# A change to a kernel

A Trainium2 kernel in raw Bass. Each change is traced through the code before it is run; then its result is given, and at the end why.

## The inputs

From the reference program:

~~~python
D_MODEL = 1024
BATCH = 1
SEQ = 256
DEPTH = 2
ATTN_HEADS = 8
HEAD_DIM = 64
ATTN_WIDTH = ATTN_HEADS * HEAD_DIM
LRU_BLOCKS = 8
LRU_BLOCK_W = 64
LRU_WIDTH = LRU_BLOCKS * LRU_BLOCK_W
MIX_WIDTH = ATTN_WIDTH + LRU_WIDTH
IN_COLS = 3 * ATTN_WIDTH + 2 * LRU_WIDTH
DILATED_PAIRS = ((128, 1), (512, 4), (2048, 16))
Q_BLOCK = 128
ROT_DIM = HEAD_DIM // 4
ROPE_THETA = 500000.0
ATTN_SCALE = 1.0 / math.sqrt(HEAD_DIM)
NEG_INF = -1e30
CONV_W = 4
LRU_C = 8.0
D_FF = 3584
N_EXPERTS = 8
TOP_K = 2
N_DENSE = (DEPTH + 1) // 2
N_MOE = DEPTH // 2
RMS_EPS = 1e-6
kernel_name = "hymba_dilated_rglru_moe_trunk"
_drawn_inputs = setup_inputs
def setup_inputs(seed: int = 0) -> dict:
    key = jax.random.key(seed)
    ks = jax.random.split(key, 26)
    f32 = jnp.float32
    def nrm(k, shape, fan_in):
        return jax.random.normal(k, shape, f32) * (fan_in ** -0.5)
    def gain(k, shape):
        return 1.0 + 0.02 * jax.random.normal(k, shape, f32)
    x = jax.random.normal(ks[0], (BATCH, SEQ, D_MODEL), f32)
    offset = jax.random.randint(ks[1], (BATCH, 1), 0, 4096, dtype=jnp.int32)
    positions = (offset + jnp.arange(SEQ, dtype=jnp.int32)[None, :]).astype(jnp.int32)
    u = jax.random.uniform(ks[2], (DEPTH, LRU_WIDTH), f32, 0.9, 0.999)
    a0 = u ** (1.0 / LRU_C)
    lru_lambda = jnp.log(a0) - jnp.log1p(-a0)
    return {
        "x": x,
        "positions": positions,
        "pre_mix_g": gain(ks[3], (DEPTH, D_MODEL)),
        "w_in": nrm(ks[4], (DEPTH, D_MODEL, IN_COLS), D_MODEL),
        "conv_w": nrm(ks[5], (DEPTH, CONV_W, LRU_WIDTH), CONV_W),
        "conv_b": 0.02 * jax.random.normal(ks[6], (DEPTH, LRU_WIDTH), f32),
        "w_rgate": nrm(ks[7], (DEPTH, LRU_BLOCKS, LRU_BLOCK_W, LRU_BLOCK_W), LRU_BLOCK_W),
        "b_rgate": 0.02 * jax.random.normal(ks[8], (DEPTH, LRU_WIDTH), f32),
        "w_igate": nrm(ks[9], (DEPTH, LRU_BLOCKS, LRU_BLOCK_W, LRU_BLOCK_W), LRU_BLOCK_W),
        "b_igate": 0.02 * jax.random.normal(ks[10], (DEPTH, LRU_WIDTH), f32),
        "lru_lambda": lru_lambda,
        "attn_out_g": gain(ks[11], (DEPTH, ATTN_WIDTH)),
        "lru_out_g": gain(ks[12], (DEPTH, LRU_WIDTH)),
        "w_out": nrm(ks[13], (DEPTH, MIX_WIDTH, D_MODEL), MIX_WIDTH),
        "post_mix_g": gain(ks[14], (DEPTH, D_MODEL)),
        "pre_ffn_g": gain(ks[15], (DEPTH, D_MODEL)),
        "post_ffn_g": gain(ks[16], (DEPTH, D_MODEL)),
        "dense_w_gate": nrm(ks[17], (N_DENSE, D_MODEL, D_FF), D_MODEL),
        "dense_w_up": nrm(ks[18], (N_DENSE, D_MODEL, D_FF), D_MODEL),
        "dense_w_down": nrm(ks[19], (N_DENSE, D_FF, D_MODEL), D_FF),
        "router_w": nrm(ks[20], (N_MOE, D_MODEL, N_EXPERTS), D_MODEL),
        "moe_w_gate": nrm(ks[21], (N_MOE, N_EXPERTS, D_MODEL, D_FF), D_MODEL),
        "moe_w_up": nrm(ks[22], (N_MOE, N_EXPERTS, D_MODEL, D_FF), D_MODEL),
        "moe_w_down": nrm(ks[23], (N_MOE, N_EXPERTS, D_FF, D_MODEL), D_FF),
    }
def setup_inputs(seed=0):
    import zlib
    import numpy as np
    out = dict(_drawn_inputs(seed))
    spreads = {}
    factors = {'b_rgate': 8.0, 'b_igate': 8.0}
    for name, (base, spread) in spreads.items():
        noise = np.random.default_rng([zlib.crc32(name.encode()), seed]).standard_normal(out[name].shape)
        drawn = base * np.exp(spread * noise) if base else spread * noise
        out[name] = __import__('jax').numpy.asarray(drawn.astype(out[name].dtype))
    for name, factor in factors.items():
        out[name] = (out[name] * factor).astype(out[name].dtype)
    return out
~~~

## The kernel

This version passes the check below. Parts that the changes do not touch are left out, as marked.

~~~python
from contextlib import ExitStack
import math
import numpy as np
import concourse.bass as bass
from concourse import mybir
F32 = mybir.dt.float32
F32R = mybir.dt.float32r
I32 = mybir.dt.int32
ALU = mybir.AluOpType
ACT = mybir.ActivationFunctionType
AX_X = mybir.AxisListType.X
P = 128
T = 256
TT = T // P
D = 1024
DK = D // P
LAYERS = 2
HEADS, DH = 8, 64
AW = HEADS * DH
LW = 512
LJ = LW // P
ROT = DH // 4
HALF = ROT // 2
TAPS = 4
FF = 3584
EXPERTS = 8
EPS = 1e-6
NEG = -1e30
SCALE = 1.0 / math.sqrt(DH)
UCOLS = 2048
HCOLS = UCOLS // 2
RING = 7
AHEAD = 7
FC = UCOLS // DK
NCH = FF // FC
FPC = FC // P
EC = 512
ENC = FF // EC
ETC = EC // P
C = 128
NCHUNK = -(-T // C)
NCAND = (NCHUNK - 1) * EXPERTS
NEXTRA = (2 * T - 1) // C
NITEM = EXPERTS + NEXTRA
IN_ORDER = [6, 7, 8, 9, 0, 1, 2, 3, 4, 5]
OUT_ORDER = [2, 3, 0, 1]
def dense_units():
    order = [("gate", 0), ("up", 0)]
    for c in range(1, NCH):
        order += [("gate", c), ("up", c), ("down", c - 1)]
    return order + [("down", NCH - 1)]
def expert_units():
    def two(kind, c):
        return [(kind, c, 0), (kind, c, 1)]
    order = two("gate", 0) + two("up", 0)
    for c in range(1, ENC):
        order += two("gate", c) + two("up", c) + two("down", c - 1)
    return order + two("down", ENC - 1)
DENSE_UNITS = dense_units()
EXPERT_UNITS = expert_units()
NEU = len(EXPERT_UNITS)
PRE = []
# ... lines 63 to 67 left out
NPRE = len(PRE)
assert NEU % RING == 0 and (2 * NEU) % AHEAD == 0
PRE_AT = {u: n for n, u in enumerate(PRE)}
PARAM_COLS = [("conv_w", LAYERS * LJ * TAPS),
# ... lines 72 to 74 left out
CONST_COLS = [("ident", P), ("tri", P), ("iota", P), ("mask", T), ("inv_freq", HALF),
              ("first", EXPERTS), ("chunk0", NCAND), ("cand_e", NCAND), ("nth", NEXTRA)]
def columns(table):
    at, out = 0, {}
    for name, n in table:
        out[name] = (at, at + n)
        at += n
    return out, at
PAR, NPAR = columns(PARAM_COLS)
CON, NCON = columns(CONST_COLS)
# ... lines 85 to 87 left out
    def put(name, v):
        a, b = CON[name]
        c[:, a:b] = v
# ... lines 91 to 103 left out
PRE_MIX, ATTN, POST_MIX, PRE_FFN, POST_FFN = range(5)
def stat(layer, which, tt):
    return (layer * 5 + which) * TT + tt
def build(nc, x, positions, consts, params, gains, gate_blocks, in_units, out_units,
          dense_gate, dense_up, dense_down, moe_gate, moe_up, moe_down, out):
    with ExitStack() as ctx:
        def sb(name, shape, dt=F32):
            return ctx.enter_context(nc.sbuf_tensor(name, shape, dt))
        def sem(name):
            return ctx.enter_context(nc.semaphore(name))
# ... lines 114 to 116 left out
        xs = sb("xs", [P, TT, D])
        hn = sb("hn", [P, TT, D])
        hT_hi = sb("hT_hi", [P, DK, T], F32R)
        hT_lo = sb("hT_lo", [P, DK, T], F32R)
        gain = sb("gain", [P, 3, D])
# ... lines 122 to 145 left out
        rstd = sb("rstd", [P, 10 * LAYERS])
# ... lines 147 to 161 left out
        def flat(t):
            return t[:, :, :].rearrange("p a b -> p (a b)")
        v_at = hn[:, :, 0:AW]
# ... lines 165 to 177 left out
        y_sum = qk
        q_hi, k_hi = act_hi, act_lo
        q_lo, k_lo = hT_lo[:, 0:LJ, :], hT_hi[:, 0:LJ, :]
        psum = ctx.enter_context(nc.psum_tensor("psum", [P, 8, 512], F32))
        ps = [psum[:, i, :] for i in range(8)]
        NORM_BANKS = (0, 1, 6, 7)
        def cc(name, a=None, b=None):
            lo, hi = CON[name]
            return con[:, lo + (a or 0):(lo + b) if b is not None else hi]
        def pc(name, i):
            lo, _ = PAR[name]
            return par[:, lo + i:lo + i + 1]
        ident = cc("ident")
# ... lines 191 to 200 left out
        half_done = sem("half_done")
# ... lines 202 to 205 left out
        hn_ready = sem("hn_ready")
# ... lines 207 to 230 left out
        v_evac = sem("v_evac")
# ... lines 232 to 248 left out
        silu_ready = sem("silu_ready")
# ... lines 250 to 266 left out
        tok_hi_ready = sem("tok_hi_ready")
        tok_ready = sem("tok_ready")
        ye_ready = sem("ye_ready")
        comb_ready = sem("comb_ready")
# ... lines 271 to 275 left out
        def _(sync):
            sync.dma_start(xs[:, 0, :], x[0]).then_inc(x_loaded[0], 16)
            sync.dma_start(xs[:, 1, :], x[1]).then_inc(x_loaded[1], 16)
            sync.dma_start(gain[:, 0, :], gains[0:1].partition_broadcast(P)).then_inc(pre_gain_loaded, 16)
            sync.dma_start(con[:, :], consts).then_inc(consts_loaded, 16)
            sync.dma_start(par[:, :], params).then_inc(params_loaded, 16)
# ... lines 282 to 293 left out
            def item_loads(item, expert, units=EXPERT_UNITS):
                for n, (kind, c, i) in enumerate(units):
                    sync.wait_ge(lo_ready, item * (2 * NEU) + 2 * (NPRE + n - RING + 1))
                    sync.dma_start(ring[:, (NPRE + n) % RING, :],
                                   source_e[kind][expert, 2 * c + i]).then_inc(unit_loaded[(NPRE + n) % RING], 16)
# ... lines 299 to 307 left out
            for tt in range(TT):
                sync.wait_ge(x_updated, TT * (2 * LAYERS - 1) + tt + 1)
                sync.dma_start(out[tt], xs[:, tt, :]).then_inc(stored, 16)
            sync.wait_ge(stored, 16 * TT)
        @block.gpsimd
# ... lines 313 to 328 left out
        def _(pe):
            def product(dst, stationary, moving, start, stop):
                s_hi, s_lo = stationary
                m_hi, m_lo = moving
                pe.matmul(dst, s_hi, m_hi, start=start, stop=False)
                pe.matmul(dst, s_hi, m_lo, start=False, stop=False)
                return pe.matmul(dst, s_lo, m_hi, start=False, stop=stop)
            def half_at(h):
                return w_hi[:, h % AHEAD, :], w_lo[:, h % AHEAD, :]
            def cols(w, lo, n, width):
                return lambda k: tuple(v[:, k * width + lo:k * width + lo + n] for v in w)
            def hT(k, a=0, b=T):
                return hT_hi[:, k, a:b], hT_lo[:, k, a:b]
            def norm_transposes(layer, which):
                n = 2 * layer + (which == PRE_FFN)
                if n == 0:
                    pe.wait_ge(consts_loaded, 16)
                for tt in range(TT):
                    pe.wait_ge(hn_ready, TT * n + tt + 1)
                    for b, bank in enumerate(NORM_BANKS):
                        for k in (2 * b, 2 * b + 1):
                            mm = pe.transpose(ps[bank][:, (k % 2) * T + tt * P:(k % 2) * T + tt * P + P],
                                              hn[:, tt, k * P:(k + 1) * P], ident)
                        if tt == TT - 1:
                            mm.then_inc(norm_tr, 1)
            def norm_wait(layer, which, s):
                pe.wait_ge(hT_ready, 4 * (2 * layer + (which == PRE_FFN)) + 2 * (s + 1))
            def channels(n, bank, layer=None):
                for s in range(2):
                    if layer is not None:
                        norm_wait(layer, PRE_MIX, s)
                    pe.wait_ge(lo_ready, 2 * n + s + 1)
                    for j in range(2):
                        w = cols(half_at(2 * n + s), j * P, P, FC)
                        for k in range(4):
                            mm = product(ps[bank + j][:, 0:T], w(k), hT(4 * s + k),
                                         start=(s == 0 and k == 0), stop=(s == 1 and k == 3))
                    mm.then_inc(half_done, 1)
            def tokens(n, bank, at, halves=(0, 1)):
                for s in halves:
                    pe.wait_ge(lo_ready, 2 * n + s + 1)
                    w = cols(half_at(2 * n + s), 0, FC, FC)
                    for tt in range(TT):
                        for k in range(4):
                            mm = product(ps[bank + tt][:, at * FC:(at + 1) * FC],
                                         hT(4 * s + k, tt * P, (tt + 1) * P), w(k),
                                         start=(s == 0 and k == 0), stop=(s == 1 and k == 3))
                    mm.then_inc(half_done, 1)
            def last_rows(n, stationary):
                pe.wait_ge(lo_ready, 2 * n + 2)
                for tt in range(TT):
                    for s in range(2):
                        for half in range(2):
                            w = cols(half_at(2 * n + s), half * 512, 512, D)(0)
                            mm = product(ps[2 + 2 * tt + half], stationary(s, tt), w, start=False, stop=(s == 1))
                        if tt == TT - 1:
                            mm.then_inc(half_done, 1)
                    if tt == 0:
                        mm.then_inc(tile0_done, 1)
# ... lines 388 to 426 left out
                def scores(h):
                    if h >= 2:
                        pe.wait_ge(masked_ready, HEADS * layer + h - 1)
                    lo = (h % 2) * DH
                    def q(a, b):
                        return q_hi[lo:lo + DH, h // 2, a:b], q_lo[lo:lo + DH, h // 2, a:b]
                    def k(a, b):
                        return k_hi[lo:lo + DH, h // 2, a:b], k_lo[lo:lo + DH, h // 2, a:b]
                    product(ps[h % 2][:, 0:P], q(0, P), k(0, P), start=True, stop=True)
                    product(ps[h % 2][:, P:3 * P], q(P, T), k(0, T), start=True, stop=True).then_inc(scores_ready, 1)
                def turn(h):
                    pe.wait_ge(probs_ready, HEADS * layer + h + 1)
                    if h >= 2:
                        pe.wait_ge(probsT_ready, HEADS * layer + h - 1)
                    for b in range(3):
                        mm = pe.transpose(ps[4 + h % 2][:, b * P:(b + 1) * P], probs[:, h % 2, b * P:(b + 1) * P], ident)
                    mm.then_inc(probs_tr, 1)
                def weigh(h):
                    pe.wait_ge(probsT_ready, HEADS * layer + h + 1)
                    if h == 0:
                        pe.wait_ge(v_evac, layer + 1)
                    d = slice(h * DH, (h + 1) * DH)
                    pT = probsT[:, h % 2, :]
                    pe.matmul(ps[6][:, d], pT[:, 0:P], v_at[:, 0, d], start=True, stop=True)
                    pe.matmul(ps[7][:, d], pT[:, P:2 * P], v_at[:, 0, d], start=True, stop=False)
                    pe.matmul(ps[7][:, d], pT[:, 2 * P:3 * P], v_at[:, 1, d],
                              start=False, stop=True).then_inc(pv_done, 1)
# ... lines 454 to 460 left out
                def project(n, s, k):
                    pe.wait_ge(lo_ready, 2 * n + s + 1)
                    for tt in range(TT):
                        for half in range(2):
                            w = cols(half_at(2 * n + s), half * 512, 512, D)(0)
                            mm = product(ps[2 + 2 * tt + half], hT(k, tt * P, (tt + 1) * P), w,
                                         start=(k == LJ), stop=False)
                    mm.then_inc(half_done, 1)
# ... lines 469 to 484 left out
            def dense():
                norm_transposes(0, PRE_FFN)
                for n, (kind, c) in enumerate(DENSE_UNITS):
# ... lines 488 to 498 left out
                    for s in range(2):
# ... lines 500 to 510 left out
                        else:
                            at = T * (kind == "up")
                            for f in range(FPC):
                                w = cols(half_at(2 * n + s), f * P, P, FC)
                                for k in range(4):
                                    mm = product(ps[bank + f][:, at:at + T], w(k), hT(4 * s + k),
                                                 start=(s == 0 and k == 0), stop=(s == 1 and k == 3))
                        mm.then_inc(half_done, 1)
            mixer(0)
            dense()
# ... lines 521 to 537 left out
            pe.matmul(ps[4][:, 2 * EXPERTS:3 * EXPERTS], ones[:, :], mask_te[:, 0, :], start=True, stop=False)
            pe.matmul(ps[4][:, 2 * EXPERTS:3 * EXPERTS], ones[:, :], mask_te[:, 1, :],
                      start=False, stop=True).then_inc(slots_mm, 1)
            def gather(b):
                for k in range(4):
                    for tt in range(TT):
                        mm = pe.matmul(ps[b][:, k * C:(k + 1) * C],
                                       hn[:, tt, (4 * b + k) * P:(4 * b + k + 1) * P], pick[:, tt, :],
                                       start=(tt == 0), stop=(tt == TT - 1))
                mm.then_inc(gathered, 1)
            pe.wait_ge(pick_ready, 1)
            gather(0)
            gather(1)
            pe.wait_ge(routed, 1)
            extras = pe.value_load(extra_i[0:1, 0:1], min_val=0, max_val=NEXTRA)
            with pe.Fori(0, extras + EXPERTS) as item:
                def turn_prod(c):
                    pe.wait_ge(prod_ready, item * ENC + (NCH + c + 1))
                    for f in range(ETC):
                        mm = pe.transpose(ps[6][:, f * C:(f + 1) * C], prod[:, c % 2, f * P:(f + 1) * P], ident)
                    mm.then_inc(prod_tr, 1)
                for n, (kind, c, i) in enumerate(EXPERT_UNITS):
                    if (kind, c) == ("gate", 0):
                        pe.wait_ge(tok_ready, item * 2 + (i + 1))
                    if (kind, c, i) == ("gate", 1, 0):
                        pe.wait_ge(comb_added, item * 4 + 1)
                    if (kind, c, i) == ("up", c, 0) and c >= 1:
                        turn_prod(c - 1)
                    if (kind, c, i) == ("down", ENC - 2, 1):
                        pe.wait_ge(silu_ready, item * ENC + (NCH + ENC))
                        pe.wait_ge(pick_ready, item + 2)
                        gather(0)
                        turn_prod(ENC - 1)
                    if kind == "down" and i == 0:
                        pe.wait_ge(act_ready, item * ENC + (NCH + c + 1))
                    for s in range(2):
                        h = 2 * (NPRE + n) + s
                        pe.wait_ge(lo_ready, item * (2 * NEU) + (h + 1))
                        if kind == "down":
                            f = 2 * i + s
# ... lines 578 to 582 left out
                        else:
                            w = cols(half_at(h), 0, EC, EC)
                            for k in range(2):
                                kk = 4 * i + 2 * s + k
                                mm = product(ps[2 * (c % 2) + (kind == "up")], hT(kk, 0, C), w(k),
                                             start=(kk == 0), stop=(kk == DK - 1))
                        mm.then_inc(half_done, 1)
                    if (kind, c, i) == ("down", 0, 1):
                        pe.wait_ge(pick_g_ready, item + 1)
                        for tt in range(TT):
                            mm = pe.transpose(ps[7][:, tt * P:(tt + 1) * P], pick_g[:, tt, :], ident)
                        mm.then_inc(pick_tr, 1)
                gather(1)
                pe.wait_ge(pick_gT_ready, item + 1)
                pe.wait_ge(ye_ready, item + 1)
                for o, bank in enumerate((2, 3, 6, 7)):
                    tt, half = o // 2, o % 2
                    pe.matmul(ps[bank], pick_gT[:, tt * P:(tt + 1) * P],
                              ye[:, half * 512:(half + 1) * 512], start=True, stop=True).then_inc(comb_ready, 1)
        @block.scalar
        def _(act):
            act.dma_start(pos_i[:, :], positions).then_inc(pos_loaded, 16)
            def load_layer(layer):
                if layer == 0:
                    act.wait_ge(cleared, 2)
                else:
                    act.wait_ge(gates_mm, LJ * layer)
                act.dma_start(gain[:, 1:3, :], gains[LAYERS * 2 + 2 * layer:LAYERS * 2 + 2 * layer + 2]
                              .partition_broadcast(P)).then_inc(gain_loaded, 16)
                for h in range(2):
                    act.dma_start(blocks[h * 64:(h + 1) * 64, :, :, h * 64:(h + 1) * 64],
                                  gate_blocks[layer, h]).then_inc(blocks_loaded[h], 16)
            def load_pre_gain(n):
                act.wait_ge(hn_ready, TT * n)
                act.dma_start(gain[:, 0, :], gains[n:n + 1].partition_broadcast(P)).then_inc(pre_gain_loaded, 16)
            split_next = [0]
            def split_hi(h, item=None):
                n = h // 2
                loaded, done = 16 * (n // RING + 1), h - AHEAD + 1
                if item is not None:
                    loaded, done = item * (16 * NEU // RING) + loaded, item * (2 * NEU) + done
                if h % 2 == 0:
                    act.wait_ge(unit_loaded[n % RING], loaded)
                if h >= AHEAD:
                    act.wait_ge(half_done, done)
                act.activation(w_hi[:, h % AHEAD, :], ring[:, n % RING, (h % 2) * HCOLS:(h % 2 + 1) * HCOLS],
                               ACT.Copy).then_inc(hi_ready, 1)
            def keep_up(units, halves=AHEAD):
                while split_next[0] < 2 * units + halves:
                    split_hi(split_next[0])
                    split_next[0] += 1
            def sumsq(r, rows):
                if r >= 1:
                    act.wait_ge(sumsq_ready, r)
                act.activation(junk[:, 0:rows.free_size()], rows, ACT.Square,
                               accum_out=ssq[:, r:r + 1]).then_inc(sumsq_ready, 1)
            def sumsq_x(layer, which):
                for tt in range(TT):
                    s = 2 * layer + (which == PRE_FFN)
                    if s == 0:
                        act.wait_ge(x_loaded[tt], 16)
                    else:
                        act.wait_ge(x_updated, TT * (s - 1) + tt + 1)
                    sumsq(stat(layer, which, tt), xs[:, tt, :])
            def tokens_of(tt):
                return psum[:, 2 + 2 * tt:4 + 2 * tt, :].rearrange("p a b -> p (a b)")
            def norm_hi(layer, which):
                n = 2 * layer + (which == PRE_FFN)
                for b, bank in enumerate(NORM_BANKS):
                    if n == 0 and b == 2:
                        keep_up(0, 1)
                    act.wait_ge(norm_tr, 4 * n + b + 1)
                    act.activation(hT_hi[:, 2 * b:2 * b + 2, :], ps[bank].rearrange("p (a t) -> p a t", a=2),
                                   ACT.Copy).then_inc(hT_hi_ready, 1)
            def small_functions():
                act.wait_ge(params_loaded, 16)
                a, b = PAR["router_w"]
                act.activation(rw_hi[:, :, :], par[:, a:b].rearrange("p (k e) -> p k e", k=DK),
                               ACT.Copy).then_inc(rw_hi_ready, 1)
                act.wait_ge(angles_ready, 1)
                act.activation(cs[:, :, :, :], small[:, 2:4, :, :], ACT.Sin).then_inc(cs_ready, 1)
                act.wait_ge(explam_ready, 1)
                act.activation(sp[:, 1, :], sp[:, 0, :], ACT.Exp, scale=-1.0).then_inc(explam_ready, 1)
            sumsq_x(0, PRE_MIX)
            def mixer(layer):
# ... lines 668 to 674 left out
                for i in range(2):
                    act.wait_ge(half_done, 2 * (first + i + 1))
                    act.activation(u_pad[:, 2 * i:2 * i + 2, TAPS - 1:], psum[:, 2 * i:2 * i + 2, 0:T],
                                   ACT.Copy).then_inc(u_evac, 1)
                    keep_up(first + i + 1)
                for i in range(2):
                    act.wait_ge(half_done, 2 * (first + i + 3))
                    act.activation(lru_g[:, 2 * i:2 * i + 2, :], psum[:, 4 + 2 * i:6 + 2 * i, 0:T],
                                   ACT.Gelu_apprx_tanh).then_inc(gelu_ready, 1)
# ... lines 684 to 709 left out
                               scale=1.0 / LW).then_inc(rmsR_ready, 1)
                for i, (bank, hi) in enumerate(((4, q_hi), (6, k_hi))):
                    act.wait_ge(qk_tr, 4 * layer + 2 * (i + 1))
                    act.activation(hi[:, :, :],
                                   psum[:, bank:bank + 2, :].rearrange("p b (a t) -> p (b a) t", a=2),
                                   ACT.Copy).then_inc(qkT_hi_ready, 1)
                act.wait_ge(half_done, 2 * (first + 10))
                act.activation(v_at, psum[:, 2:4, :], ACT.Copy).then_inc(v_evac, 1)
                for h in range(HEADS):
                    if h == 5:
                        act.wait_ge(mixR_f32, layer + 1)
                        act.activation(hT_hi[:, LJ:DK, :], lru_y[:, :, :], ACT.Copy).then_inc(mixR_hi, 1)
                    act.wait_ge(masked_ready, HEADS * layer + h + 1)
                    for tt, c in enumerate((slice(0, P), slice(P, 3 * P))):
                        ins = act.activation(probs[:, h % 2, c], masked[:, h % 2, c], ACT.Exp, scale=SCALE,
                                             bias=negmax[:, h % 2, 2 + tt:3 + tt], accum_out=den[:, h, tt:tt + 1])
                    ins.then_inc(probs_ready, 1)
                for tt in range(TT):
                    act.wait_ge(o_ready, TT * layer + tt + 1)
                    sumsq(stat(layer, ATTN, tt), o_at[:, tt, :])
                keep_up(first + 10)
                keep_up(first + 11)
                for b in range(2):
                    act.wait_ge(o_tr, 2 * layer + b + 1)
# ... lines 734 to 740 left out
                sumsq(stat(layer, POST_MIX, 0), tokens_of(0))
                act.wait_ge(half_done, 2 * (first + 14))
                sumsq(stat(layer, POST_MIX, 1), tokens_of(1))
                sumsq_x(layer, PRE_FFN)
# ... lines 745 to 750 left out
            for n, (kind, c) in enumerate(DENSE_UNITS):
                if kind == "up":
                    act.wait_ge(half_done, 2 * (n0 + n + 1))
                    bank = (0, 6)[c % 2]
                    act.activation(silu[:, c % 2, :].rearrange("p (f t) -> p f t", f=FPC), psum[:, bank:bank + 2, 0:T],
                                   ACT.Silu).then_inc(silu_ready, 1)
                if n + 1 < len(DENSE_UNITS):
                    keep_up(n0 + n + 1)
                if kind == "up":
                    act.wait_ge(prod_ready, c + 1)
                    act.activation(act_hi[:, FPC * (c % 2):FPC * (c % 2 + 1), :],
                                   prod[:, c % 2, :].rearrange("p (f t) -> p f t", f=FPC),
                                   ACT.Copy).then_inc(act_hi_ready, 1)
            act.wait_ge(tile0_done, 2)
            sumsq(stat(0, POST_FFN, 0), tokens_of(0))
            act.wait_ge(half_done, 2 * (n0 + len(DENSE_UNITS)))
            sumsq(stat(0, POST_FFN, 1), tokens_of(1))
            sumsq_x(1, PRE_MIX)
            mixer(1)
            act.wait_ge(top_diff, 1)
            act.activation(top[:, 3, :], top[:, 2, :], ACT.Exp).then_inc(exp_diff, 1)
            def tok_hi(first, banks=(0, 1)):
                for b in banks:
                    act.wait_ge(gathered, first + (b + 1))
                    act.activation(hT_hi[:, 4 * b:4 * b + 4, 0:C], ps[b].rearrange("p (k c) -> p k c", k=4),
                                   ACT.Copy).then_inc(tok_hi_ready, 1)
            tok_hi(0)
            act.wait_ge(routed, 1)
            extras = act.value_load(extra_i[0:1, 0:1], min_val=0, max_val=NEXTRA)
            with act.Fori(0, extras + EXPERTS) as item:
                def turned_hi(c):
                    act.wait_ge(prod_tr, item * ENC + (c + 1))
                    act.activation(act_hi[:, :, (c % 2) * P:(c % 2 + 1) * P], ps[6].rearrange("p (f c) -> p f c", f=ETC),
                                   ACT.Copy).then_inc(act_hi_ready, 1)
                for n, (kind, c, i) in enumerate(EXPERT_UNITS):
                    if kind == "up" and i == 1:
                        act.wait_ge(half_done, item * (2 * NEU) + 2 * (NPRE + n + 1))
                        act.activation(silu[:, c % 2, :], ps[2 * (c % 2)], ACT.Silu).then_inc(silu_ready, 1)
                    if kind == "gate" and i == 1 and c >= 1:
                        turned_hi(c - 1)
                    if (kind, c, i) == ("down", ENC - 2, 0):
                        turned_hi(ENC - 1)
                    if (kind, c, i) == ("down", ENC - 1, 0):
                        tok_hi(item * 2 + 2, (0,))
                    if (kind, c, i) == ("down", 0, 1):
                        act.wait_ge(pick_tr, item + 1)
                        act.activation(pick_gT, ps[7][:, 0:T], ACT.Copy).then_inc(pick_gT_ready, 1)
                    if (kind, c, i) == ("down", ENC - 1, 1):
                        act.wait_ge(half_done, item * (2 * NEU) + 2 * (NPRE + NEU))
                        act.activation(ye, psum[:, 4:6, :].rearrange("p a b -> p (a b)"),
                                       ACT.Copy).then_inc(ye_ready, 1)
                    for s in range(2):
                        split_hi(2 * (NPRE + n) + s + AHEAD, item)
                tok_hi(item * 2 + 2, (1,))
            for tt in range(TT):
                act.wait_ge(comb_added, (extras + EXPERTS) * 4 + (2 * tt - 1))
                sumsq(stat(1, POST_FFN, tt), y_sum[:, tt, :])
        @block.vector
        def _(dve):
            links = [0]
            def link(ins):
                links[0] += 1
                ins.then_inc(dve_chain, 1)
                dve.wait_ge(dve_chain, links[0])
            split_next = [0]
            def split_lo(h, item=None):
                ready = h + 1 if item is None else item * (2 * NEU) + (h + 1)
                dve.wait_ge(hi_ready, ready)
                dve.tensor_tensor(w_lo[:, h % AHEAD, :],
                                  ring[:, (h // 2) % RING, (h % 2) * HCOLS:(h % 2 + 1) * HCOLS],
                                  w_hi[:, h % AHEAD, :].bitcast(F32), ALU.subtract).then_inc(lo_ready, 1)
            def keep_up(units, halves=AHEAD):
                while split_next[0] < 2 * units + halves:
                    split_lo(split_next[0])
                    split_next[0] += 1
            def minus(dst, value, hi):
                return dve.tensor_tensor(dst, value, hi.bitcast(F32), ALU.subtract)
            dve.memset(ones[:, :], 1.0).then_inc(cleared, 1)
# ... lines 829 to 854 left out
            def router_lo():
                dve.wait_ge(rw_hi_ready, 1)
                a, b = PAR["router_w"]
                minus(rw_lo[:, :, :], par[:, a:b].rearrange("p (k e) -> p k e", k=DK), rw_hi[:, :, :])
            la, lb = PAR["lru_lambda"]
            lam = par[:, la:lb]
            def softplus_start():
                dve.wait_ge(params_loaded, 16)
                dve.scalar_tensor_tensor(out=sp[:, 0, :], in0=lam, scalar=-1.0, in1=lam, op0=ALU.mult,
                                         op1=ALU.max).then_inc(explam_ready, 1)
# ... lines 865 to 881 left out
            def normalise(layer, which):
                n = 2 * layer + (which == PRE_FFN)
                dve.wait_ge(pre_gain_loaded, 16 * (n + 1))
                for tt in range(TT):
                    r = stat(layer, which, tt)
                    dve.wait_ge(rstd_ready, r + 1)
                    dve.scalar_tensor_tensor(out=hn[:, tt, :], in0=xs[:, tt, :], scalar=rstd[:, r:r + 1],
                                             in1=gain[:, 0, :], op0=ALU.mult, op1=ALU.mult).then_inc(hn_ready, 1)
                for b, bank in enumerate(NORM_BANKS):
                    if n == 0 and b == 2:
                        keep_up(0, 1)
                    dve.wait_ge(hT_hi_ready, 4 * n + b + 1)
                    minus(hT_lo[:, 2 * b:2 * b + 2, :], ps[bank].rearrange("p (a t) -> p a t", a=2),
                          hT_hi[:, 2 * b:2 * b + 2, :]).then_inc(hT_ready, 1)
            def post_norm(layer, which, src):
                dve.wait_ge(gain_loaded, 16 * (layer + 1))
                g = 1 + (which == POST_FFN)
                for tt in range(TT):
                    r = stat(layer, which, tt)
                    if src is from_banks:
                        dve.wait_ge(sumsq_ready, r + 1)
                    link(dve.tensor_tensor(hn[:, tt, :], src(tt), gain[:, g, :], ALU.mult))
                    dve.wait_ge(rstd_ready, r + 1)
                    dve.scalar_tensor_tensor(out=xs[:, tt, :], in0=hn[:, tt, :], scalar=rstd[:, r:r + 1],
                                             in1=xs[:, tt, :], op0=ALU.mult, op1=ALU.add).then_inc(x_updated, 1)
            def from_banks(tt):
                return psum[:, 2 + 2 * tt:4 + 2 * tt, :].rearrange("p a b -> p (a b)")
# ... lines 909 to 979 left out
                def mask_head(h):
                    dve.wait_ge(scores_ready, HEADS * layer + h + 1)
                    if h >= 2:
                        dve.wait_ge(probs_ready, HEADS * layer + h - 1)
                    dve.tensor_tensor_reduce(masked[:, h % 2, 0:P], ps[h % 2][:, 0:P], cc("mask", P, T), 1.0, 3 * NEG,
                                             ALU.add, ALU.max, negmax[:, h % 2, 0:1])
                    link(dve.tensor_tensor_reduce(masked[:, h % 2, P:3 * P], ps[h % 2][:, P:3 * P], cc("mask"), 1.0,
                                                  3 * NEG, ALU.add, ALU.max, negmax[:, h % 2, 1:2]))
                    dve.tensor_scalar(negmax[:, h % 2, 2:4], negmax[:, h % 2, 0:2], -SCALE, None,
                                      ALU.mult).then_inc(masked_ready, 1)
                def turned(h):
                    dve.wait_ge(probs_tr, HEADS * layer + h + 1)
                    if h >= 2:
                        dve.wait_ge(pv_done, HEADS * layer + h - 1)
                    dve.tensor_copy(probsT[:, h % 2, :], ps[4 + h % 2][:, 0:3 * P]).then_inc(probsT_ready, 1)
# ... lines 995 to 1045 left out
            for n, (kind, c) in enumerate(DENSE_UNITS):
                if kind == "up":
                    bank = (0, 6)[c % 2]
                    dve.wait_ge(silu_ready, c + 1)
                    two = [v[:, c % 2, :].rearrange("p (f t) -> p f t", f=FPC) for v in (prod, silu)]
                    dve.tensor_tensor(two[0], two[1], psum[:, bank:bank + 2, T:2 * T], ALU.mult).then_inc(prod_ready, 1)
                if n + 1 < len(DENSE_UNITS):
                    keep_up(n0 + n + 1)
                if kind == "up":
                    f = slice(FPC * (c % 2), FPC * (c % 2 + 1))
                    dve.wait_ge(act_hi_ready, c + 1)
                    minus(act_lo[:, f, :], two[0], act_hi[:, f, :]).then_inc(act_ready, 1)
            post_norm(0, POST_FFN, from_banks)
            dve.wait_ge(x_updated, TT * 2)
# ... lines 1060 to 1066 left out
            def col(i):
                return top[:, i, :].unsqueeze(2).to_broadcast([P, TT, EXPERTS])
            first = cc("first").unsqueeze(1).to_broadcast([P, TT, EXPERTS])
            def one_hot(logits, best, dst):
                link(dve.tensor_reduce(top[:, best, :], logits, AX_X, ALU.max))
                link(dve.tensor_tensor(lg[:, 4, :, :], logits, col(best), ALU.is_equal))
                link(dve.tensor_tensor(lg[:, 4, :, :], lg[:, 4, :, :], first, ALU.mult))
                link(dve.tensor_reduce(top[:, 4, :], lg[:, 4, :, :], AX_X, ALU.max))
                link(dve.tensor_tensor(dst, lg[:, 4, :, :], col(4), ALU.is_equal))
# ... lines 1076 to 1088 left out
            def one_hots(dst, item, gated, done):
                for tt in range(TT):
                    g = item_gate[:, tt, bass.ds(item, 1)] if gated else None
                    ins = dve.tensor_scalar(dst[:, tt, :], cc("iota", 0, C), item_slot[:, tt, bass.ds(item, 1)], g,
                                            ALU.is_equal, *([ALU.mult] if gated else []))
                ins.then_inc(done, 1)
            one_hots(pick, 0, False, pick_ready)
            def tok_lo(first, banks=(0, 1)):
                for b in banks:
                    dve.wait_ge(tok_hi_ready, first + (b + 1))
                    minus(hT_lo[:, 4 * b:4 * b + 4, 0:C], ps[b].rearrange("p (k c) -> p k c", k=4),
                          hT_hi[:, 4 * b:4 * b + 4, 0:C]).then_inc(tok_ready, 1)
            def by_chunk(v):
                return v.rearrange("p (m e) -> p m e", e=EXPERTS)
            chunks = [P, NCHUNK - 1, EXPERTS]
            link(dve.tensor_tensor(by_chunk(cand[:, 0, :]), cnt[:, :].unsqueeze(1).to_broadcast(chunks),
                                   by_chunk(cc("chunk0")), ALU.is_gt))
# ... lines 1106 to 1139 left out
            with dve.Fori(0, extras + EXPERTS) as item:
                def turned_lo(c):
                    dve.wait_ge(act_hi_ready, item * ENC + (NCH + c + 1))
                    minus(act_lo[:, :, (c % 2) * P:(c % 2 + 1) * P], ps[6].rearrange("p (f c) -> p f c", f=ETC),
                          act_hi[:, :, (c % 2) * P:(c % 2 + 1) * P]).then_inc(act_ready, 1)
                for n, (kind, c, i) in enumerate(EXPERT_UNITS):
                    if kind == "up" and i == 1:
                        dve.wait_ge(silu_ready, item * ENC + (NCH + c + 1))
                        dve.tensor_tensor(prod[:, c % 2, :], silu[:, c % 2, :], ps[2 * (c % 2) + 1],
                                          ALU.mult).then_inc(prod_ready, 1)
                    if kind == "gate" and i == 1 and c >= 1:
                        turned_lo(c - 1)
                    if (kind, c, i) == ("gate", 1, 0):
                        dve.wait_ge(gathered, item * 2 + 2)
                        one_hots(pick_g, item, True, pick_g_ready)
                    if (kind, c, i) == ("gate", 3, 0):
                        one_hots(pick, item + 1, False, pick_ready)
                    if (kind, c, i) == ("down", ENC - 2, 0):
                        turned_lo(ENC - 1)
                    if (kind, c, i) == ("down", ENC - 1, 0):
                        tok_lo(item * 2 + 2, (0,))
                    for s in range(2):
                        split_lo(2 * (NPRE + n) + s + AHEAD, item)
                tok_lo(item * 2 + 2, (1,))
                for o, bank in enumerate((2, 3, 6, 7)):
                    tt, half = o // 2, o % 2
                    dst = y_sum[:, tt, half * 512:(half + 1) * 512]
                    dve.wait_ge(comb_ready, item * 4 + (o + 1))
                    dve.tensor_tensor(dst, dst, ps[bank], ALU.add).then_inc(comb_added, 1)
            dve.wait_ge(comb_added, (extras + EXPERTS) * 4 + 1)
            post_norm(1, POST_FFN, lambda tt: y_sum[:, tt, :])
def kernel(**inputs):
# ... lines 1172 to 1175 left out
    def per_partition(v, pieces):
        return v.reshape(LAYERS, pieces, P).transpose(2, 0, 1).reshape(P, LAYERS * pieces)
# ... lines 1178 to 1181 left out
    def columns_in_units(w):
        n, _, cols = w.shape
        return keep(w.reshape(n, DK, P, cols // FC, FC).transpose(0, 3, 2, 1, 4).reshape(n, cols // FC, P, UCOLS))
    def rows_in_units(w):
        n, rows, _ = w.shape
        return keep(w.reshape(n, rows // 256, 2, P, D).transpose(0, 1, 3, 2, 4).reshape(n, rows // 256, P, UCOLS))
    def columns_in_half_units(w):
        n, _, cols = w.shape
        w = w.reshape(n, 2, 4, P, cols // EC, EC).transpose(0, 4, 1, 3, 2, 5)
        return keep(w.reshape(n, 2 * cols // EC, P, UCOLS))
    def gate_block(w):
        return w.reshape(LAYERS, LJ, 2, 64, 64).transpose(0, 2, 3, 1, 4)
# ... lines 1194 to 1211 left out
    args = {n: nc.dram_tensor(n, v.shape, mybir.dt.from_np(v.dtype), kind="ExternalInput").ap()
            for n, v in arrays.items()}
    args["out"] = nc.dram_tensor("out", (TT, P, D), F32, kind="ExternalOutput").ap()
# ... lines 1215 to 1218 left out
~~~

## The check

Each version is built for the chip and then run in the instruction-level simulator with its race detector on. The run must end, and the outputs must be finite and agree with the reference within bounds. A version can fail by a data race, a semaphore race, a deadlock, NaN or inf, wrong values, a read of memory that it has not written, or a refusal by the build. The simulator fills memory that was never written with NaN and refuses most reads of bytes that still belong to an earlier tile.

## Change 1, to the kernel above

~~~diff
--- before.py
+++ after.py
@@ -181,6 +181,7 @@
         psum = ctx.enter_context(nc.psum_tensor("psum", [P, 8, 512], F32))
         ps = [psum[:, i, :] for i in range(8)]
         NORM_BANKS = (0, 1, 6, 7)
+        TOKEN_BANKS = (7, 3)
         def cc(name, a=None, b=None):
             lo, hi = CON[name]
             return con[:, lo + (a or 0):(lo + b) if b is not None else hi]
@@ -344,8 +345,9 @@
                 if n == 0:
                     pe.wait_ge(consts_loaded, 16)
                 for tt in range(TT):
-                    pe.wait_ge(hn_ready, TT * n + tt + 1)
                     for b, bank in enumerate(NORM_BANKS):
+                        if b % 2 == 0:
+                            pe.wait_ge(hn_ready, 2 * (TT * n + tt) + b // 2 + 1)
                         for k in (2 * b, 2 * b + 1):
                             mm = pe.transpose(ps[bank][:, (k % 2) * T + tt * P:(k % 2) * T + tt * P + P],
                                               hn[:, tt, k * P:(k + 1) * P], ident)
@@ -541,7 +543,7 @@
             def gather(b):
                 for k in range(4):
                     for tt in range(TT):
-                        mm = pe.matmul(ps[b][:, k * C:(k + 1) * C],
+                        mm = pe.matmul(ps[TOKEN_BANKS[b]][:, k * C:(k + 1) * C],
                                        hn[:, tt, (4 * b + k) * P:(4 * b + k + 1) * P], pick[:, tt, :],
                                        start=(tt == 0), stop=(tt == TT - 1))
                 mm.then_inc(gathered, 1)
@@ -563,11 +565,12 @@
                         pe.wait_ge(comb_added, item * 4 + 1)
                     if (kind, c, i) == ("up", c, 0) and c >= 1:
                         turn_prod(c - 1)
-                    if (kind, c, i) == ("down", ENC - 2, 1):
-                        pe.wait_ge(silu_ready, item * ENC + (NCH + ENC))
+                    if (kind, c, i) == ("down", ENC - 2, 0):
                         pe.wait_ge(pick_ready, item + 2)
                         gather(0)
+                    if (kind, c, i) == ("down", ENC - 1, 0):
                         turn_prod(ENC - 1)
+                        gather(1)
                     if kind == "down" and i == 0:
                         pe.wait_ge(act_ready, item * ENC + (NCH + c + 1))
                     for s in range(2):
@@ -592,7 +595,6 @@
                         for tt in range(TT):
                             mm = pe.transpose(ps[7][:, tt * P:(tt + 1) * P], pick_g[:, tt, :], ident)
                         mm.then_inc(pick_tr, 1)
-                gather(1)
                 pe.wait_ge(pick_gT_ready, item + 1)
                 pe.wait_ge(ye_ready, item + 1)
                 for o, bank in enumerate((2, 3, 6, 7)):
@@ -613,7 +615,7 @@
                     act.dma_start(blocks[h * 64:(h + 1) * 64, :, :, h * 64:(h + 1) * 64],
                                   gate_blocks[layer, h]).then_inc(blocks_loaded[h], 16)
             def load_pre_gain(n):
-                act.wait_ge(hn_ready, TT * n)
+                act.wait_ge(hn_ready, 2 * TT * n)
                 act.dma_start(gain[:, 0, :], gains[n:n + 1].partition_broadcast(P)).then_inc(pre_gain_loaded, 16)
             split_next = [0]
             def split_hi(h, item=None):
@@ -713,8 +715,6 @@
                     act.activation(hi[:, :, :],
                                    psum[:, bank:bank + 2, :].rearrange("p b (a t) -> p (b a) t", a=2),
                                    ACT.Copy).then_inc(qkT_hi_ready, 1)
-                act.wait_ge(half_done, 2 * (first + 10))
-                act.activation(v_at, psum[:, 2:4, :], ACT.Copy).then_inc(v_evac, 1)
                 for h in range(HEADS):
                     if h == 5:
                         act.wait_ge(mixR_f32, layer + 1)
@@ -724,6 +724,9 @@
                         ins = act.activation(probs[:, h % 2, c], masked[:, h % 2, c], ACT.Exp, scale=SCALE,
                                              bias=negmax[:, h % 2, 2 + tt:3 + tt], accum_out=den[:, h, tt:tt + 1])
                     ins.then_inc(probs_ready, 1)
+                    if h == 0:
+                        act.wait_ge(half_done, 2 * (first + 10))
+                        act.activation(v_at, psum[:, 2:4, :], ACT.Copy).then_inc(v_evac, 1)
                 for tt in range(TT):
                     act.wait_ge(o_ready, TT * layer + tt + 1)
                     sumsq(stat(layer, ATTN, tt), o_at[:, tt, :])
@@ -772,7 +775,7 @@
             def tok_hi(first, banks=(0, 1)):
                 for b in banks:
                     act.wait_ge(gathered, first + (b + 1))
-                    act.activation(hT_hi[:, 4 * b:4 * b + 4, 0:C], ps[b].rearrange("p (k c) -> p k c", k=4),
+                    act.activation(hT_hi[:, 4 * b:4 * b + 4, 0:C], ps[TOKEN_BANKS[b]].rearrange("p (k c) -> p k c", k=4),
                                    ACT.Copy).then_inc(tok_hi_ready, 1)
             tok_hi(0)
             act.wait_ge(routed, 1)
@@ -788,10 +791,11 @@
                         act.activation(silu[:, c % 2, :], ps[2 * (c % 2)], ACT.Silu).then_inc(silu_ready, 1)
                     if kind == "gate" and i == 1 and c >= 1:
                         turned_hi(c - 1)
-                    if (kind, c, i) == ("down", ENC - 2, 0):
+                    if (kind, c, i) == ("down", ENC - 2, 1):
+                        tok_hi(item * 2 + 2, (0,))
                         turned_hi(ENC - 1)
                     if (kind, c, i) == ("down", ENC - 1, 0):
-                        tok_hi(item * 2 + 2, (0,))
+                        tok_hi(item * 2 + 2, (1,))
                     if (kind, c, i) == ("down", 0, 1):
                         act.wait_ge(pick_tr, item + 1)
                         act.activation(pick_gT, ps[7][:, 0:T], ACT.Copy).then_inc(pick_gT_ready, 1)
@@ -801,7 +805,6 @@
                                        ACT.Copy).then_inc(ye_ready, 1)
                     for s in range(2):
                         split_hi(2 * (NPRE + n) + s + AHEAD, item)
-                tok_hi(item * 2 + 2, (1,))
             for tt in range(TT):
                 act.wait_ge(comb_added, (extras + EXPERTS) * 4 + (2 * tt - 1))
                 sumsq(stat(1, POST_FFN, tt), y_sum[:, tt, :])
@@ -885,8 +888,9 @@
                 for tt in range(TT):
                     r = stat(layer, which, tt)
                     dve.wait_ge(rstd_ready, r + 1)
-                    dve.scalar_tensor_tensor(out=hn[:, tt, :], in0=xs[:, tt, :], scalar=rstd[:, r:r + 1],
-                                             in1=gain[:, 0, :], op0=ALU.mult, op1=ALU.mult).then_inc(hn_ready, 1)
+                    for d in (slice(0, D // 2), slice(D // 2, D)):
+                        dve.scalar_tensor_tensor(out=hn[:, tt, d], in0=xs[:, tt, d], scalar=rstd[:, r:r + 1],
+                                                 in1=gain[:, 0, d], op0=ALU.mult, op1=ALU.mult).then_inc(hn_ready, 1)
                 for b, bank in enumerate(NORM_BANKS):
                     if n == 0 and b == 2:
                         keep_up(0, 1)
@@ -1096,7 +1100,7 @@
             def tok_lo(first, banks=(0, 1)):
                 for b in banks:
                     dve.wait_ge(tok_hi_ready, first + (b + 1))
-                    minus(hT_lo[:, 4 * b:4 * b + 4, 0:C], ps[b].rearrange("p (k c) -> p k c", k=4),
+                    minus(hT_lo[:, 4 * b:4 * b + 4, 0:C], ps[TOKEN_BANKS[b]].rearrange("p (k c) -> p k c", k=4),
                           hT_hi[:, 4 * b:4 * b + 4, 0:C]).then_inc(tok_ready, 1)
             def by_chunk(v):
                 return v.rearrange("p (m e) -> p m e", e=EXPERTS)
@@ -1154,13 +1158,13 @@
                         one_hots(pick_g, item, True, pick_g_ready)
                     if (kind, c, i) == ("gate", 3, 0):
                         one_hots(pick, item + 1, False, pick_ready)
-                    if (kind, c, i) == ("down", ENC - 2, 0):
+                    if (kind, c, i) == ("down", ENC - 2, 1):
+                        tok_lo(item * 2 + 2, (0,))
                         turned_lo(ENC - 1)
                     if (kind, c, i) == ("down", ENC - 1, 0):
-                        tok_lo(item * 2 + 2, (0,))
+                        tok_lo(item * 2 + 2, (1,))
                     for s in range(2):
                         split_lo(2 * (NPRE + n) + s + AHEAD, item)
-                tok_lo(item * 2 + 2, (1,))
                 for o, bank in enumerate((2, 3, 6, 7)):
                     tt, half = o // 2, o % 2
                     dst = y_sum[:, tt, half * 512:(half + 1) * 512]
~~~

### Trace

1. Hunks in order.
 - `TOKEN_BANKS = (7, 3)` is a new name.
 - `norm_transposes`: the `hn_ready` wait moves to once per half row.
 - `gather`: output goes to banks 7 and 3 instead of 0 and 1.
 - PE item loop: `gather(0)` moves to ("down",5,0), without the `silu_ready` wait. `turn_prod(6)` and `gather(1)` move to ("down",6,0). The tail `gather(1)` goes.
 - `load_pre_gain`: threshold `2 * TT * n`.
 - ACT mixer: the `v_at` copy moves after head 0's exponentials.
 - `tok_hi`: new banks; calls at ("down",5,1) and ("down",6,0), tail call gone.
 - `normalise`: two half-row instructions, each incrementing `hn_ready`.
 - `tok_lo`: new banks, calls moved as on ACT.

2. Constants: ENC = 7, NEU = 42, AHEAD = 7, NCHUNK = 2, NEXTRA = 3. The last units are n=38 ("down",5,0), 39 ("down",5,1), 40 ("down",6,0), 41 ("down",6,1). Let B = 2*NPRE. PE at unit n waits for `lo_ready` item*84+B+2n+s+1. DVE at unit n splits halves B+2n+7 and B+2n+8.

3. `hn_ready`: two halves by two rows give 4 per norm. For n=0, tt=0 the PE waits 1 before b=0 and 2 before b=2; for tt=1, 3 and 4. For n=3, tt=1 it waits 15 and 16, and 16 is the total. b=0,1 covers k=0..3, columns 0..511, which is the first slice; b=2,3 covers the second. `load_pre_gain(n)` waits 4n, which is all n earlier norms. Printed users agree; any waiter in omitted lines cannot be judged.

4. `v_at` move: can ACT at head 0 wait on something that needs V? Head 0 needs `masked_ready`, which needs `scores_ready` from banks 0 and 1. `weigh(0)` still has `pe.wait_ge(v_evac, layer + 1)`, and ACT issues the copy before head 1's wait. The PE order of V and `scores(0)` lies in omitted mixer lines, but neither printed operation needs `v_evac`. Nothing printed makes a cycle.

5. First gathers, before the loop: item 0 reads bank 7 and bank 3 through `tok_hi(0)` and `tok_lo`. Item 0's bank 3 is next written at ("up",1), after ("gate",0,1) waited `tok_ready` 2. Bank 7 is next written by the `pick_g` transposes, later still. That closes the start.

6. `gather(0)` at n=38 writes bank 7. Its earlier contents are the `pick_g` transposes, read by ACT at n=9 into `pick_gT`. Does anything order that read first? ACT issues later `split_hi` halves after it, DVE's `split_lo` waits on `hi_ready`, and PE waits on `lo_ready` for halves around B+76. The Trainium skill's PSUM page says ScalarE and VectorE queues are strict FIFO, so the later completion covers the earlier read. `pick` for item+1 is covered by `pick_ready` item+2. The dropped `silu_ready` wait guarded bank 0, no longer written here.

7. `gather(1)` at n=40 writes bank 3. Its last use was "up" c=5, read by DVE's product; PE waited on that through `turn_prod(5)` and `prod_ready`. Safe to write.

8. `hT` overwrite: `tok_hi` at n=39 follows ACT's wait on `half_done` for ("up",6,1), and DVE's `tok_lo` follows `silu_ready` for c=6. All gate/up reads are finished.

9. Deadlock around n=38 to 40? At item 0, ACT at n=39 waits `gathered` 3, issued by PE at n=38, and then `prod_tr` 7, issued by PE at the start of n=40. PE gets through n=39 with halves up to B+79, split at n=36. PE's `act_ready` wait for c=6 stands after `turn_prod(6)` and `gather(1)`; DVE supplies it at n=39. ACT's `gathered` 4 comes from PE before that wait. No cycle.

10. Now the release of the new banks: the combine writes banks 2, 3, 6, 7 after the unit loop. Bank 7: `tok_lo(...,(0,))` at DVE n=39 precedes `turned_lo(6)`, whose `act_ready` PE awaits at n=40. ACT's `tok_hi` for bank 7 precedes `turned_hi(6)`, whose `act_hi_ready` gates that. Bank 7 is free before the combine.

11. Bank 3: readers are `tok_hi` (ACT, n=40) and `tok_lo` (DVE, n=40). PE's waits between `gather(1)` and the combine are `act_ready` for c=6, `lo_ready` for n=40 and 41, `pick_gT_ready` and `ye_ready`. ACT's read is covered, since `ye` at n=41 is issued after `tok_hi` on the same FIFO.

12. Is DVE's read covered? `act_ready` 7 is incremented at DVE n=39, before `tok_lo(1)`. The highest `lo_ready` PE awaits is for half B+83, and 83 = 2*38+7, so it is met at DVE n=38. The `lo_ready` path does not order it.

13. Might `ye_ready` carry it indirectly? ACT before `ye` waits `half_done` (from PE) and, in `split_hi` of half B+88, `unit_loaded` of unit NPRE+44. That load in turn waits `lo_ready` 84+2*(NPRE+2-6) = B+76 relative to the item, also before DVE n=40. `tok_hi` waits only on `gathered`. No path from `tok_lo(1)`.

14. `tok_lo(1)` increments `tok_ready` to item*2+4, but PE waits for that only at the next item's ("gate",0,1), after the combine. So in item 0, `pe.matmul(ps[3], ...)` at o=1, with `start=True`, has no order against DVE reading `ps[3]` in `minus`. The omitted lines of the "down" branch, after `f = 2*i + s`, show no wait; the visible ones show none on `tok_ready`. The skill's PSUM page adds that a TensorE write and a VectorE read in one bank and quadrant collide.

15. Before the change, the second gather used bank 1, which the combine never writes; the next item's `tok_ready` wait was enough. Choosing bank 3 makes the combine the next writer, and the existing wait stands too late.

16. Weighing: norms, V copy, `hT` reuse and bank 7 close. Bank 3 between `tok_lo(1)` and combine o=1 is unordered in every item. In usual timing DVE would read long before the combine, so values might still be right, but the race detector should report the missing order. The forecast is a data race on PSUM bank 3.

Verdict before the run: it fails with a data race (chance of passing: 6 in 100).

### Result

The version failed with a data race.

~~~text
PsumBankConflict: PSUM bank conflict (core 0): PE WRITE(psum) and the earlier DVE READ(psum) both use PSUM bank 3, partitions 0-31, and nothing orders them: the earlier instruction is DVE instruction #613 and engine PE is only synchronized with DVE instructions through #610.
Prior Instruction I-7712 : DVE TensorTensor wait:S[tok_hi_ready]>=R[DVE_tmp_7709] out=[dt.float32r@hT_lo_set+1024:[[2048, 128], [256, 4], [1, 128]]] in=[dt.float32@psum_set+1536:[[4096, 128], [1, 512]], dt.float32@hT_hi_set+1024:[[2048, 128], [256, 4], [1, 128]]] op=AluOpType.subtract  update:S[tok_ready]++1
Current Instruction I-5160 :  PE Matmult out=[dt.float32@psum_set+1536:[[4096, 128], [1, 512]]] in=[dt.float32@lru_d_set+512:[[1024, 128], [1, 512]], dt.float32@lru_g_set+512:[[1024, 128], [1, 128]]] start_tensor_calc=True stop_tensor_calc=True tile_size=(128, 128) tile_position=(0, 0)  update:S[comb_ready]++1
~~~

## Trying a fix

Steps 11 to 14 found this fault. `psum_set+1536` is bank 3, DVE #613 is `tok_lo`'s second `minus`, and the PE write is combine o=1. PE's knowledge ending at #610 fits `act_ready`. The combine can wait for the `tok_ready` increment, count `item * 2 + 4`.

~~~diff
--- before.py
+++ after.py
@@ -598,4 +598,5 @@
                 pe.wait_ge(pick_gT_ready, item + 1)
                 pe.wait_ge(ye_ready, item + 1)
+                pe.wait_ge(tok_ready, item * 2 + 4)
                 for o, bank in enumerate((2, 3, 6, 7)):
                     tt, half = o // 2, o % 2
~~~

Two increments come before the loop and two per item, so `item * 2 + 4` is reached exactly by DVE's read of bank 3. That read needs `gathered` and `tok_hi_ready`, both supplied from PE work before the wait, so no cycle forms. The next item's increments follow on DVE itself. Later items and the last rows remain unrun; their printed waits on `comb_added` and `gathered` appear to hold. Chance of passing: 91 in 100.

The patched version passed the check.

The run confirms that the wait closes the reported conflict and that no second fault shows in the simulator; the patched version was not run on a chip. It cures the fault. The wait stands before o=0, so the write of bank 2 waits too, and that overlap is given up; just before o=1 would do. "Two increments come before the loop" rests partly on a left-out call of `tok_lo`, though the printed `tok_ready` waits agree.

## Why change 1 failed

The rule comes from the Trainium skill's PSUM page: accesses by two engines to one bank and quadrant must be ordered. Before the change the second gather's data sat in bank 1, which the combine never writes, so the next item's `tok_ready` wait sufficed. A chip has the same missing wait; if DVE lagged into the combine, the page predicts a collision or wrong data (not run).

The trace in hindsight. The forecast was right, with the right cause. Steps 12 and 14 decided it. One false number, in step 12: "`act_ready` 7 is incremented at DVE n=39". The wait is `item * ENC + (NCH + c + 1)`; NCH is 3584/256 = 14, so at item 0 the value is 21. The conclusion stands, and #610 supports it. Step 4 also names a bank too many for head 0: `scores(0)` and `mask_head(0)` use `ps[h % 2]`, which is bank 0 alone; nothing in its conclusion rests on bank 1. The recounts of half B+83, B+76 and `tok_ready` item*2+4 hold. Steps 3 and 4 left omitted mixer and waiter lines open, and step 14 rested on an omitted "down" branch; the message settles the last, and the patched version ends without a fault from the others. The trace named no second fault.

To carry over. When a change moves a matmul result to another PSUM bank, list that bank's next writer and check that it is ordered after every reader of the new contents, directly or through other engines; a wait that protected the old bank may come too late.
